# A change to a kernel

A Trainium2 kernel in Tile. Each change is traced through the code before it is run; then its result is given, and at the end why.

## The inputs

From the reference program:

~~~python
D_MODEL = 2048
BATCH = 1
SEQ = 256
DEPTH = 1
RWKV_WIDTH = D_MODEL // 2
RWKV_HEAD_DIM = 64
RWKV_HEADS = RWKV_WIDTH // RWKV_HEAD_DIM
DECAY_LORA = max(32, int(round(1.8 * RWKV_WIDTH ** 0.5 / 32)) * 32)
AAA_LORA = max(32, int(round(1.8 * RWKV_WIDTH ** 0.5 / 32)) * 32)
GATE_LORA = max(32, int(round(0.6 * RWKV_WIDTH ** 0.8 / 32)) * 32)
RWKV_COLS = 3 * RWKV_WIDTH + DECAY_LORA + AAA_LORA + GATE_LORA
RWKV_SPLITS = (RWKV_WIDTH, 2 * RWKV_WIDTH, 3 * RWKV_WIDTH,
               3 * RWKV_WIDTH + DECAY_LORA, 3 * RWKV_WIDTH + DECAY_LORA + AAA_LORA)
GN_EPS = 64e-5
L2_EPS = 1e-12
POOL_WIDTH = D_MODEL // 2
POOL_WINDOWS = (2, 4, 8, 16)
POOL_GROUPS = len(POOL_WINDOWS)
POOL_GROUP_DIM = POOL_WIDTH // POOL_GROUPS
IN_COLS = RWKV_COLS + POOL_WIDTH + 2 * D_MODEL
IN_SPLITS = (RWKV_COLS, RWKV_COLS + POOL_WIDTH, RWKV_COLS + POOL_WIDTH + D_MODEL)
D_FF = int(math.ceil(8 * D_MODEL / 3 / 256)) * 256
MACARON_WEIGHT = 0.5
NORM_EPS = 1e-6
def setup_inputs(seed: int = 0) -> dict:
    key = jax.random.key(seed)
    ks = iter(jax.random.split(key, 40))
    L, D, W = DEPTH, D_MODEL, RWKV_WIDTH
    def nrm(shape, scale):
        return jax.random.normal(next(ks), shape, jnp.float32) * scale
    def gain(shape):
        return 1.0 + nrm(shape, 0.1)
    return {
        'x': nrm((BATCH, SEQ, D), 1.0),
        'ln_ffn1_pre': gain((L, D)),
        'ln_ffn1_post': gain((L, D)),
        'ffn1_gate': nrm((L, D, D_FF), D ** -0.5),
        'ffn1_up': nrm((L, D, D_FF), D ** -0.5),
        'ffn1_down': nrm((L, D_FF, D), D_FF ** -0.5),
        'ln_mix_pre': gain((L, D)),
        'ln_mix_post': gain((L, D)),
        'w_in': nrm((L, D, IN_COLS), D ** -0.5),
        'rwkv_mu': jax.random.uniform(next(ks), (L, RWKV_COLS), jnp.float32),
        'rwkv_w0': jax.random.uniform(next(ks), (L, W), jnp.float32, -6.0, -0.5),
        'rwkv_w2': nrm((L, DECAY_LORA, W), 0.1),
        'rwkv_a0': nrm((L, W), 0.3),
        'rwkv_a2': nrm((L, AAA_LORA, W), 0.1),
        'rwkv_g2': nrm((L, GATE_LORA, W), GATE_LORA ** -0.5),
        'rwkv_k_k': 0.85 + nrm((L, W), 0.1),
        'rwkv_k_a': gain((L, W)),
        'rwkv_r_k': nrm((L, RWKV_HEADS, RWKV_HEAD_DIM), 0.1),
        'rwkv_gn_w': gain((L, W)),
        'rwkv_gn_b': nrm((L, W), 0.01),
        'w_proj_a': nrm((L, W, D), W ** -0.5),
        'pool_w': nrm((L, POOL_GROUPS, POOL_GROUP_DIM, POOL_GROUP_DIM), POOL_GROUP_DIM ** -0.5),
        'pool_scale': gain((L, POOL_WIDTH)),
        'w_proj_b': nrm((L, POOL_WIDTH, D), POOL_WIDTH ** -0.5),
        'w_out': nrm((L, D, D), D ** -0.5),
        'ln_ffn2_pre': gain((L, D)),
        'ln_ffn2_post': gain((L, D)),
        'ffn2_gate': nrm((L, D, D_FF), D ** -0.5),
        'ffn2_up': nrm((L, D, D_FF), D ** -0.5),
        'ffn2_down': nrm((L, D_FF, D), D_FF ** -0.5),
    }
def setup_inputs(seed=0):
    import zlib
    import numpy as np
    out = dict(_drawn_inputs(seed))
    spreads = {}
    factors = {'rwkv_w2': 3.902, 'rwkv_gn_b': 8.0}
    for name, (base, spread) in spreads.items():
        noise = np.random.default_rng([zlib.crc32(name.encode()), seed]).standard_normal(out[name].shape)
        drawn = base * np.exp(spread * noise) if base else spread * noise
        out[name] = jnp.asarray(drawn.astype(out[name].dtype))
    for name, factor in factors.items():
        out[name] = (out[name] * factor).astype(out[name].dtype)
    return out
~~~

## The kernel

This version passes the check below. Parts that the changes do not touch are left out, as marked.

~~~python
import itertools
import math
from contextlib import ExitStack
import concourse.bass as bass
import concourse.tile as tile
from concourse import mybir
from concourse.masks import make_identity
F32 = mybir.dt.float32
F32R = mybir.dt.float32r
AF = mybir.ActivationFunctionType
ALU = mybir.AluOpType
AX = mybir.AxisListType
PSUM = bass.MemoryType.PSUM
P = 128
D = 2048
S = 256
DFF = 5632
NKD = D // P
NKF = DFF // P
W = 1024
NKW = W // P
HD = 64
C = 64
NCH = S // C
RCOLS = 3360
POOL_WINDOWS = (2, 4, 8, 16)
NORM_EPS = 1e-6
GN_EPS = 64e-5
DECAY_C = math.exp(-0.5)
W32_BUFS = 4
WS_BUFS = 5
BOOST = 2000
MM, MC = 0.2265, 0.12
NUNITS = 33
STAG = 10
TB = 4
ROWS = [("ln_mix_pre", 16), ("ln_ffn2_pre", 16), ("mu", 26), ("w0", 8), ("a0", 8),
        ("k_k", 8), ("k_a", 8)]
ROWS2 = [("r_k", 8), ("gn_w", 8), ("gn_b", 8), ("pool_scale", 8)]
class Block:
    def __init__(s, tc, ctx):
        s.tc = tc
        s.nc = nc = tc.nc
        E = ctx.enter_context
        s.n = 0
        s.cp = E(tc.tile_pool(name="cp", bufs=1))
        s.wp = E(tc.tile_pool(name="wp", bufs=3))
        s.up = E(tc.tile_pool(name="up", bufs=NUNITS))
        s.tp = E(tc.tile_pool(name="tp", bufs=TB))
        s.sp = E(tc.tile_pool(name="sp", bufs=4))
        s.dp = E(tc.tile_pool(name="dp", bufs=1, space=bass.MemoryType.DRAM))
        s.pm = E(tc.tile_pool(name="pm", bufs=4, space=PSUM))
        s.pt = E(tc.tile_pool(name="pt", bufs=4, space=PSUM))
        s.ident = s.const([P, P], "ident")
        make_identity(nc, s.ident)
        s.mhalf = s.const([P, 16], "mhalf")
        nc.gpsimd.memset(s.mhalf, -0.5)
    def nm(s, p):
        s.n += 1
        return f"{p}_{s.n}"
    def const(s, shape, name, dt=F32):
        return s.cp.tile(list(shape), dt, tag=name, name=name)
    def unit(s, shape=(P, 1024), dt=F32, p="u"):
        return s.up.tile(list(shape), dt, tag="u", name=s.nm(p))
    def tmp(s, p="t"):
        return s.tp.tile([P, 512], F32, tag="t", name=s.nm(p))
    def rtmp(s, p="r"):
        return s.tp.tile([P, 256], F32, tag="r", name=s.nm(p), bufs=3)
    def small(s, w, tag, bufs=4):
        return s.sp.tile([P, w], F32, tag=tag, name=s.nm(tag), bufs=bufs)
    def psum(s, p="pt"):
        return s.pt.tile([P, 512], F32, tag="pt", name=s.nm(p))
    def load_w(s, w, k0, nk, c0, cw, split=False):
# ... lines 74 to 76 left out
        for j in range(k0, k0 + nk, step):
            n = min(step, k0 + nk - j)
            w32 = s.wp.tile([P, 1024], F32, tag="w32", name=s.nm("w32"), bufs=W32_BUFS)
            wH = s.wp.tile([P, 1024], F32R, tag="wH", name=s.nm("wH"), bufs=WS_BUFS)
            wL = s.wp.tile([P, 1024], F32R, tag="wL", name=s.nm("wL"), bufs=WS_BUFS)
# ... lines 82 to 91 left out
    def split_w(s, fill):
        w32 = s.wp.tile([P, 1024], F32, tag="w32", name=s.nm("w32"), bufs=W32_BUFS)
        wH = s.wp.tile([P, 1024], F32R, tag="wH", name=s.nm("wH"), bufs=WS_BUFS)
        wL = s.wp.tile([P, 1024], F32R, tag="wL", name=s.nm("wL"), bufs=WS_BUFS)
        fill(w32.rearrange("p (a b) -> p a b", a=2))
        s.nc.scalar.copy(wH, w32)
        s.nc.vector.tensor_tensor(out=wL, in0=w32, in1=wH.bitcast(F32), op=ALU.subtract)
        return [t.rearrange("p (a b) -> p a b", a=2) for t in (wH, wL)]
    def mm3(s, ps, aH, aL, bH, bL, start, stop):
        nc = s.nc
        nc.tensor.matmul(ps, aH, bH, start=start, stop=False)
        nc.tensor.matmul(ps, aH, bL, start=False, stop=False)
        nc.tensor.matmul(ps, aL, bH, start=False, stop=stop)
    def gemm_tok(s, w, c0, at, KT, evac, lead=False, trail=False, first=False):
        pss = [s.pm.tile([P, 512], F32, tag="mm", name=s.nm("mm")) for _ in range(2)]
        def do(k, wH, wL, h):
            xH, xL = at(k)
            s.mm3(pss[h], xH[:, h * P:h * P + P], xL[:, h * P:h * P + P], wH, wL,
                  k == 0, k == KT - 1)
# ... lines 111 to 138 left out
    def tok_g(s, w, c0, at, KT, evac):
        pss = [s.pm.tile([P, 512], F32, tag="mm", name=s.nm("mm")) for _ in range(2)]
        for k0 in range(0, KT, 4):
            for k, wH, wL in s.load_w(w, k0, min(4, KT - k0), c0, 512):
                xH, xL = at(k)
                for h in range(2):
                    s.mm3(pss[h], xH[:, h * P:h * P + P], xL[:, h * P:h * P + P], wH, wL,
                          k == 0, k == KT - 1)
                    yield 3 * MM
        with s.tc.high_priority(offset=BOOST):
            for h in range(2):
                evac(h, pss[h])
    def pair_g(s, w, cols, at, KT, kh, evacs):
        pss = [[s.pm.tile([P, 512], F32, tag="mm", name=s.nm("mm")) for _ in range(2)]
               for _ in cols]
        for k0, k1 in ((0, kh), (kh, KT)):
            for i, c0 in enumerate(cols):
                for k, wH, wL in s.load_w(w, k0, k1 - k0, c0, 512):
                    xH, xL = at(k)
                    for h in range(2):
                        s.mm3(pss[i][h], xH[:, h * P:h * P + P], xL[:, h * P:h * P + P],
                              wH, wL, k == 0, k == KT - 1)
                        yield 3 * MM
            yield None
        for i in range(len(cols)):
            for h in range(2):
                evacs[i](h, pss[i][h])
    def ch_g(s, w, c0, cw, at, KT, evac, kstep):
        blocks = [(b, min(P, cw - b)) for b in range(0, cw, P)]
        banks = [s.pm.tile([P, 512], F32, tag="mm", name=s.nm("mc"))
                 for _ in range(0, len(blocks), 2)]
        for k0 in range(0, KT, kstep):
            for k, wH, wL in s.load_w(w, k0, min(kstep, KT - k0), c0, cw):
                xH, xL = at(k)
                for i, (b, m) in enumerate(blocks):
                    o = banks[i // 2][:m, i % 2 * S:i % 2 * S + S]
                    h_, l_ = wH[:, b:b + m], wL[:, b:b + m]
                    one = k == 0 and i % 2 == 0
                    for n, (lh, rh) in enumerate(((h_, xH), (l_, xH), (h_, xL))):
                        s.nc.tensor.matmul(o, lh, rh, start=one and n == 0,
                                           stop=k == KT - 1 and n == 2,
                                           skip_group_check=True)
                    yield 3 * MC
        with s.tc.high_priority(offset=BOOST):
            evac([bk.rearrange("p (i t) -> p i t", i=2) for bk in banks])
    def rstd(s, ss, n):
        nc = s.nc
        t = s.small(1, "rt", bufs=2)
        nc.vector.tensor_reduce(out=t, in_=ss, axis=AX.X, op=ALU.add)
        t2 = s.small(1, "rt2", bufs=2)
        nc.vector.tensor_scalar(out=t2, in0=t, scalar1=1.0 / n, scalar2=NORM_EPS,
                                op0=ALU.mult, op1=ALU.add)
        r = s.small(1, "rs", bufs=8)
        nc.gpsimd.tensor_tensor(out=r, in0=t2, in1=s.mhalf[:, :1], op=ALU.pow)
        return r
    def new_T(s, nu):
        return [(s.unit((P, 4, S), F32R, "xH"), s.unit((P, 4, S), F32R, "xL"))
                for _ in range(nu)]
    @staticmethod
    def T_at(T):
        return lambda k: (T[k // 4][0][:, k % 4], T[k // 4][1][:, k % 4])
    def transpose_split(s, src, T, j, h, gT=None):
        nc = s.nc
        ps = s.psum("tr").rearrange("p (k t) -> p k t", k=4)
# ... lines 203 to 216 left out
    def turn(s, T1, h, src):
        s.nc.vector.transpose(out=T1[:, h * 512:h * 512 + 512], in_=src)
    def shuffle_split(s, T1, T, j):
        nc = s.nc
        x32 = s.unit((P, 4, S), F32, "x32")
        src = T1.rearrange("p (h k j c) -> p h k j c", h=2, k=4, j=4)
        dst = x32.rearrange("p k (h i c) -> p h k i c", h=2, i=4)
        for i in range(4):
            for q in range(4):
                nc.scalar.copy(dst[q * 32:q * 32 + 32, :, :, i],
                               src[i * 32:i * 32 + 32, :, :, q])
        dH, dL = T[j]
        nc.scalar.copy(dH, x32)
        nc.vector.tensor_tensor(out=dL, in0=x32, in1=dH.bitcast(F32), op=ALU.subtract)
    def sumsq(s, src, acc):
        s.nc.scalar.activation(out=s.rtmp("junk").bitcast(mybir.dt.bfloat16), in_=src, func=AF.Square, accum_out=acc)
    def ffn(s, wg, wu, wd, uT, rs, gpost, resid, emit, reload, first=False):
        nc = s.nc
        hT = s.new_T(NKF // 4)
        at = s.T_at(uT)
# ... lines 237 to 239 left out
            def ev_g(h, ps):
                sg = s.tmp("sg")
                nc.scalar.activation(out=sg, in_=ps, func=AF.Sigmoid, scale=rs[h])
                nc.vector.scalar_tensor_tensor(out=sg, in0=ps, scalar=rs[h], in1=sg,
                                               op0=ALU.mult, op1=ALU.mult)
                sig[h] = sg
            def ev_u(h, ps):
                nc.vector.scalar_tensor_tensor(out=sig[h], in0=ps, scalar=rs[h], in1=sig[h],
                                               op0=ALU.mult, op1=ALU.mult)
                s.turn(T1, h, sig[h])
                if h == 1:
                    s.shuffle_split(T1, hT, b)
            s.gemm_tok(wg, b * 512, at, NKD, ev_g, lead=(b == 0), first=first and b == 0)
            s.gemm_tok(wu, b * 512, at, NKD, ev_u)
        s.post(wd, s.T_at(hT), NKF, gpost, 0.5, resid, emit, reload)
    def post(s, wd, at, KT, gpost, fac, resid, emit, reload):
        nc = s.nc
        gb = [s.unit(p="gb") for _ in range(2)]
        fg = [[s.unit(p="fg") for _ in range(2)] for _ in range(2)]
        ss = [s.small(4, "ss") for _ in range(2)]
        def cc_(u, c):
            return u[c // 2][:, (c % 2) * 512:(c % 2) * 512 + 512]
# ... lines 262 to 264 left out
        for c in range(4):
            def ev(h, ps):
# ... lines 267 to 283 left out
                nc.vector.tensor_scalar(out=r2, in0=ss[h][:, 3:4], scalar1=kf,
                                        scalar2=part[h], op0=ALU.mult, op1=ALU.add)
                r = s.small(1, "rs", bufs=8)
                nc.gpsimd.tensor_tensor(out=r, in0=r2, in1=s.mhalf[:, :1], op=ALU.pow)
                rr[h] = r
                for hh, q in ([(0, 0), (0, 1)] if h == 0 else
                              [(1, 0), (1, 1), (0, 2), (0, 3), (1, 2), (1, 3)]):
                    o = cc_(fg[hh], q)
# ... lines 292 to 294 left out
                    emit(hh, q, o)
            s.gemm_tok(wd, c * 512, at, KT, ev, trail=(c == 3))
    def next_pre(s, gT):
        uT = s.new_T(4)
        ss = [s.small(4, "ss2") for _ in range(2)]
        rs = [None, None]
        def emit(h, c, ap):
            s.transpose_split(ap, uT, c, h, gT)
            s.sumsq(ap, ss[h][:, c:c + 1])
            if c == 3:
                rs[h] = s.rstd(ss[h], D)
        return uT, rs, emit
    def setup_mixer(s, prm):
        nc = s.nc
        s.col = {}
        def load_rows(rows, name):
            n = sum(r for _, r in rows)
# ... lines 312 to 315 left out
            for nme, r in rows:
                offs.append((nme, o, r))
                if nme == "mu":
                    nc.sync.dma_start(out=t[o:o + 26, :P],
                                      in_=prm["mu"][:26 * P].rearrange("(k p) -> k p", p=P))
                    nc.sync.dma_start(out=t[o + 26:o + 27, :RCOLS - 26 * P],
                                      in_=prm["mu"][26 * P:].unsqueeze(0))
                    o += 27
                    continue
                nc.sync.dma_start(out=t[o:o + r, :P],
                                  in_=prm[nme].rearrange("(k p) -> k p", p=P))
                o += r
            ps = s.psum("pr")
            nc.tensor.transpose(ps[:, :P], t[:, :P], s.ident)
            ct = s.const([P, o], name)
            nc.vector.tensor_copy(ct, ps[:, :o])
            for nme, o, r in offs:
                s.col[nme] = ct[:, o:o + (27 if nme == "mu" else r)]
        load_rows(ROWS, "cols1")
        load_rows(ROWS2, "cols2")
        omu = s.const([P, 27], "omu")
        nc.vector.tensor_scalar(out=omu, in0=s.col["mu"], scalar1=-1.0, scalar2=1.0,
                                op0=ALU.mult, op1=ALU.add)
        s.col["omu"] = omu
        oka = s.const([P, 8], "oka")
        nc.vector.tensor_scalar(out=oka, in0=s.col["k_a"], scalar1=-1.0, scalar2=1.0,
                                op0=ALU.mult, op1=ALU.add)
        s.col["oka"] = oka
        m = s.mask = s.const([P, 2, C], "mask")
        nc.gpsimd.memset(m, 1.0)
# ... lines 346 to 351 left out
        nc.vector.tensor_reduce(out=s.dup, in_=s.ident.rearrange("p (b d g) -> p d b g", b=4, d=2),
                                axis=AX.XY, op=ALU.add)
        s.bones = s.const([P, P], "bones")
        nc.gpsimd.memset(s.bones, 0.0)
        for h in range(2):
            nc.gpsimd.memset(s.bones[h * 64:h * 64 + 64, h * 64:h * 64 + 64], 1.0)
        s.zb = s.const([P, 2, S + 16], "zb")
        nc.gpsimd.memset(s.zb[:, :, :16], 0.0)
# ... lines 360 to 362 left out
    def shift(s, ps, m, mc, outs):
        nc = s.nc
        n = len(outs)
        z = s.tmp("z").rearrange("p (i t) -> p i t", i=2)[:m, :n]
        nc.vector.tensor_tensor(out=z, in0=ps, in1=s.rsb[:m].unsqueeze(1)
                                .to_broadcast([m, n, S]), op=ALU.mult)
        for i, out in enumerate(outs):
            zm = s.zb[:m, i, 15:]
            nc.scalar.activation(out=zm[:, 1:], in_=z[:, i], func=AF.Copy,
                                 scale=s.col["mu"][:m, mc + i:mc + i + 1])
            nc.vector.scalar_tensor_tensor(out=out, in0=z[:, i],
                                           scalar=s.col["omu"][:m, mc + i:mc + i + 1],
                                           in1=zm[:, :S], op0=ALU.mult, op1=ALU.add)
    def mixer(s, prm, uT, rs, resid, emit, gpost, reload):
        nc = s.nc
        w_in = prm["w_in"]
        at = s.T_at(uT)
        s.rsb = s.const([P, S], "rsb")
        sgb0 = s.unit((P, 2, 512), F32, "sgb0")
        def ev_sig(dst):
            def ev(h, ps):
                nc.scalar.activation(out=dst(h), in_=ps, func=AF.Sigmoid, scale=rs[h])
            return ev
        GA, GB = RCOLS + W, RCOLS + W + D
        s.gemm_tok(w_in, GB, at, NKD, ev_sig(lambda h: sgb0[:, h]), lead=True)
        for h in range(2):
            t = s.tmp("rb")
            nc.vector.tensor_copy(t[:, :P], rs[h].to_broadcast([P, P]))
            ps = s.psum("rb")
            nc.tensor.transpose(ps[:, :P], t[:, :P], s.ident)
            nc.scalar.copy(s.rsb[:, h * P:h * P + P], ps[:, :P])
# ... lines 394 to 398 left out
        def halves(dst, r, lows):
            nc.scalar.copy(dst, r)
            for R in lows:
                nc.vector.tensor_tensor(out=dst[R], in0=r[R], in1=dst[R].bitcast(F32),
                                        op=ALU.subtract)
        def ev_l(banks):
# ... lines 405 to 407 left out
            s.shift(banks[1][:32, :1], 32, 26, [zu[:32]])
            for src, dst, f in ((lo, lz[0], AF.Tanh), (hi, lz[1], AF.Copy)):
                r = s.tmp("zr")[:, :S]
                for R in (lo, hi):
                    nc.scalar.activation(out=r[R], in_=zt[src], func=f)
                halves(dst, r, (hi,))
            r = s.tmp("zr")[:, :S]
            nc.scalar.activation(out=r, in_=zs, func=AF.Sigmoid)
            nc.scalar.copy(lz[2], r)
            nc.vector.tensor_tensor(out=lz[3], in0=r, in1=lz[2].bitcast(F32),
                                    op=ALU.subtract)
            r = s.tmp("zr")[:, :S]
            for b in range(4):
                nc.scalar.activation(out=r[b * 32:b * 32 + 32], in_=zu[:32], func=AF.Sigmoid)
            halves(lz[4], r, (slice(32, 64), slice(96, 128)))
        yT = [[s.unit((P, 4, S), F32R, n_) for n_ in ("yH", "yL")] for _ in range(2)]
        z = [{}, {}]
        def z_g(hf):
            for nme, zc in (("k", 1), ("v", 2), ("r", 0)):
                z[hf][nme] = s.unit((P, 4, S), F32, "z" + nme)
                for b in range(2):
                    c0 = zc * W + hf * 512 + b * 256
                    def ev_z(banks):
                        s.shift(banks[0], P, c0 // P,
                                [z[hf][nme][:, b * 2 + i] for i in range(2)])
                    yield from s.ch_g(w_in, c0, 256, at, NKD, ev_z, 8)
        def chain(hf):
            yield from s.rwkv(hf, z[hf], lz, prm, *yT[hf])
        pT = []
        def at_b(k):
            return pT[k // 2][0][:, k % 2], pT[k // 2][1][:, k % 2]
        msp = s.dp.tile([4, P, 2, 512], F32, tag="msp", name="msp")
        def b_g(c):
            if c == 0:
                sg = [sgb0[:, 0], sgb0[:, 1]]
            else:
                sg = [s.tmp("sgb"), s.tmp("sgb")]
                yield from s.tok_g(w_in, GB + c * 512, at, NKD, ev_sig(lambda h: sg[h]))
            def ev_pb(h, ps):
                nc.vector.tensor_tensor(out=sg[h], in0=ps, in1=sg[h], op=ALU.mult)
                nc.gpsimd.dma_start(out=msp[c, :, h], in_=sg[h])
            yield from s.tok_g(prm["w_proj_b"], c * 512, at_b, NKW, ev_pb)
        def p_g():
            mix = None
            for g, win in enumerate(POOL_WINDOWS):
                mxT = s.unit((P, 2, 2, S), F32R, "mxT")
                yield from s.pool_window(g, win, at, w_in, mxT)
                if g:
                    yield from s.pool_mix(g - 1, mix, prm["pool_w"], pT)
                mix = mxT
            yield from s.pool_mix(3, mix, prm["pool_w"], pT)
        sga = []
        def ga_g(c):
            sg = s.unit((P, 2, 512), F32, "sga")
            sga.append(sg)
            yield from s.tok_g(w_in, GA + c * 512, at, NKD, ev_sig(lambda h: sg[:, h]))
        def at_a(k):
            return yT[k // 4][0][:, k % 4], yT[k // 4][1][:, k % 4]
        mT = s.new_T(4)
        mbs = {}
        def ev_pa(c):
            def ev(h, ps):
                if h == 0:
                    mbs[c] = s.unit((P, 2, 512), F32, "mb")
                    nc.gpsimd.dma_start(out=mbs[c], in_=msp[c])
                sg = sga[c][:, h]
                nc.vector.tensor_tensor(out=sg, in0=ps, in1=sg, op=ALU.mult)
                nc.vector.tensor_tensor(out=sg, in0=sg, in1=mbs[c][:, h], op=ALU.add)
                s.transpose_split(sg, mT, c, h)
            return ev
        pair = s.pair_g(prm["w_proj_a"], (0, 512), at_a, NKW, 4, (ev_pa(0), ev_pa(1)))
        def rest():
            for c in range(3):
                yield from b_g(c)
            yield from z_g(1)
            yield from b_g(3)
            for c in range(4):
                yield from ga_g(c)
            for t in pair:
                if t is None:
                    return
                yield t
        def weave(steps, fill):
            need = 0
            for more in steps:
                need += more
                while need > 0:
                    need -= next(fill, need)
        with s.tc.manual_schedule(engines={mybir.EngineType.PE}):
            for _ in s.ch_g(w_in, 3 * W, 288, at, NKD, ev_l, 4):
                pass
            for g in (z_g(0), p_g()):
                for _ in g:
                    pass
            fill = rest()
            for hf in range(2):
                weave(chain(hf), fill)
            for _ in fill:
                pass
        for _ in pair:
            pass
        for c in range(2, 4):
            s.gemm_tok(prm["w_proj_a"], c * 512, at_a, NKW, ev_pa(c))
        s.post(prm["w_out"], s.T_at(mT), NKD, gpost, 1.0, resid, emit, reload)
    def pool_window(s, g, win, at, w_in, mxT):
        nc = s.nc
        def ev_b(banks):
            nc.vector.tensor_tensor(out=s.zb[:, :, 16:], in0=banks[0],
                                    in1=s.rsb.unsqueeze(1).to_broadcast([P, 2, S]),
                                    op=ALU.mult)
            for i in range(2):
# ... lines 519 to 521 left out
                while st < win:
                    nx = s.tmp("pl")[:, :S + 16]
                    lo = 16 - (win - 2 * st)
                    nc.vector.tensor_tensor(out=nx[:, lo:], in0=cur[:, lo:],
# ... lines 526 to 528 left out
                n = win - 1
                fx = s.small(16, "fx", bufs=1)[:, :n]
                nc.vector.tensor_tensor(out=fx, in0=cur[:, 16:16 + n], in1=s.rcp[:, :n],
                                        op=ALU.mult)
# ... lines 533 to 540 left out
                nc.vector.tensor_tensor(out=mxT[:, 1, i], in0=mx,
                                        in1=mxT[:, 0, i].bitcast(F32), op=ALU.subtract)
        yield from s.ch_g(w_in, RCOLS + g * 256, 256, at, NKD, ev_b, 8)
    def pool_mix(s, g, mxT, pool_w, pT):
        nc = s.nc
        yb = s.unit((P, 2, 2, S), F32R, "yb")
        def ev(banks):
            for i in range(2):
                ps = banks[0][:, i]
                sc = s.col["pool_scale"][:, 2 * g + i:2 * g + i + 1]
                nc.scalar.activation(out=yb[:, 0, i], in_=ps, func=AF.Copy, scale=sc)
                nc.vector.scalar_tensor_tensor(out=yb[:, 1, i], in0=ps, scalar=sc,
                                               in1=yb[:, 0, i].bitcast(F32),
                                               op0=ALU.mult, op1=ALU.subtract)
        yield from s.ch_g(pool_w[g], 0, 256, lambda k: (mxT[:, 0, k], mxT[:, 1, k]), 2, ev,
                          2)
        pT.append((yb[:, 0], yb[:, 1]))
    def rwkv(s, hf, z, lz, prm, yH, yL):
        nc = s.nc
        V, A, G, T = nc.vector, nc.scalar, nc.gpsimd, nc.tensor
        col = lambda nme, i: s.col[nme][:, hf * 4 + i:hf * 4 + i + 1]
        u4 = (P, 4, S)
        hs = slice(hf * 512, hf * 512 + 512)
        cs = lambda i: slice(i * P, (i + 1) * P)
        def reg(n, *shape):
            t = s.R[n]
            if len(shape) == 2:
                return t.rearrange("p (a b) -> p a b", a=shape[0])
            if len(shape) == 3:
                return t.rearrange("p (a b c) -> p a b c", a=shape[0], b=shape[1])
            if len(shape) == 4:
                return t.rearrange("p (a b c d) -> p a b c d", a=shape[0], b=shape[1],
                                   c=shape[2])
            return t
        ch = lambda t: t.rearrange("p i (c t) -> p i c t", c=NCH)
        fl = lambda t: t.rearrange("p i t -> p (i t)")
        gr = lambda t: t.rearrange("p i (c t) -> p (i c) t", c=NCH)
        def fill_l(t):
            for n, nme in enumerate(("w2", "a2")):
                for b in range(2):
                    G.dma_start(out=t[b * 64:b * 64 + 64, n], in_=prm[nme][:, hs])
        lwH, lwL = s.split_w(fill_l)
        def lora(ps, n, q):
            for i in range(2):
                o = cs(2 * q + i)
                T.matmul(ps[:, i], lwH[:, n, o], lz[n], start=True, stop=False)
                T.matmul(ps[:, i], lwL[:, n, o], lz[n], start=False, stop=True)
        sw = reg(0, 4, S)
        yield 4
        for q in range(2):
            ps = s.psum("pw").rearrange("p (i t) -> p i t", i=2)
            lora(ps, 0, q)
            for i in range(2):
                A.activation(out=sw[:, 2 * q + i], in_=ps[:, i], func=AF.Sigmoid,
                             bias=col("w0", 2 * q + i))
        a = reg(2, 4, S)
        for q in range(2):
            ps = s.psum("pa").rearrange("p (i t) -> p i t", i=2)
            lora(ps, 1, q)
            for i in range(2):
                A.activation(out=a[:, 2 * q + i], in_=ps[:, i], func=AF.Sigmoid,
                             bias=col("a0", 2 * q + i))
        pc = reg(4, 4, S)
        one = s.mask[:, 1, C - 1:].to_broadcast([P, C])
        for i in range(4):
            for c in range(0, S, C):
                V.tensor_tensor_scan(out=pc[:, i, c:c + C], data0=one, data1=sw[:, i, c:c + C],
                                     initial=0.0, op0=ALU.mult, op1=ALU.add)
        lam = reg(0, 4, S)
        ilam = reg(1, 4, S)
        A.activation(out=fl(lam), in_=fl(pc), func=AF.Exp, scale=-DECAY_C)
        A.activation(out=fl(ilam), in_=fl(pc), func=AF.Exp, scale=DECAY_C)
        E, O = slice(0, 64), slice(64, 128)
        t5 = (2, NCH, 2, C)
        BK = [reg(7, *t5), reg(8, *t5)]
        AR = [[reg(9, *t5), reg(10, *t5)], [reg(11, *t5), reg(12, *t5)]]
        EVs, ODs = reg(13, 4, NCH, C), reg(14, 4, NCH, C)
        Xrb = reg(5, 16, C)
        Xd = s.R[4][:, :512].rearrange("p (t g) -> p t g", g=16)
        Xo = s.R[4][:, 512:].rearrange("p (g t) -> p g t", g=16)
        BKt = [reg(1, *t5), reg(2, *t5)]
        k, v = z["k"], z["v"]
        vs = reg(10, 4, S)
        vp = lambda t: t.rearrange("p i (a b t) -> p (i a) b t", a=2, b=2)
        for b in range(2):
            A.copy(vp(vs)[:, :, b], vp(v)[:, :, 1 - b])
        for pr in range(2):
            yield 3
            pss = []
            for src in (v, vs):
                ps = s.psum("pV").rearrange("p (i c) -> p i c", i=4)
                for i in range(4):
                    T.transpose(ps[:, i], src[:, i, pr * P:pr * P + P], s.ident)
                pss.append(ps)
            for b in range(2):
                c = 2 * pr + b
                pe, po = pss[1 - b], pss[b]
                A.copy(EVs[O, :, c], pe[O, :, :64])
                A.copy(ODs[E, :, c], po[E, :, 64:])
        kk = reg(3, 4, S)
        sq = reg(4, 4, S)
        for i in range(4):
            A.activation(out=kk[:, i], in_=k[:, i], func=AF.Copy, scale=col("k_k", i))
        A.activation(out=fl(sq), in_=fl(kk), func=AF.Square)
        yield 3
        ps = s.psum("pn")
        for i in range(4):
            for h in range(2):
                T.matmul(ps[:, h * 8 + 2 * i:h * 8 + 2 * i + 2], sq[:, i, h * P:h * P + P],
                         s.bones[:, 0:P:64], start=True, stop=True)
        n1 = s.small(16, "n1", bufs=1)
        V.tensor_scalar(out=n1, in0=ps[:, :16], scalar1=1e-24, scalar2=None, op0=ALU.max)
        n2 = s.small(16, "n2", bufs=1)
        G.tensor_tensor(out=n2, in0=n1, in1=s.mhalf, op=ALU.pow)
        nb = reg(4, 16, 64)
        V.tensor_copy(nb, n2.unsqueeze(2).to_broadcast([P, 16, 64]))
        nbf = nb.rearrange("p a b -> p (a b)")
        yield 8
        for q in range(2):
            ps = s.psum("pk").rearrange("p (i t) -> p i t", i=2)
            for i in range(2):
                for h in range(2):
                    o = h * 512 + (2 * q + i) * P
                    T.transpose(ps[:, i, h * P:h * P + P], nbf[:, o:o + P], s.ident)
            V.tensor_tensor(out=kk[:, 2 * q:2 * q + 2], in0=kk[:, 2 * q:2 * q + 2], in1=ps,
                            op=ALU.mult)
        k2 = reg(5, 4, S)
        for i in range(4):
            A.activation(out=k2[:, i], in_=a[:, i], func=AF.Identity, scale=col("k_a", i),
                         bias=col("oka", i))
        V.tensor_tensor(out=fl(k2), in0=fl(k2), in1=fl(k), op=ALU.mult)
        r = z["r"]
        qb = reg(6, 4, S)
        for i in range(4):
            V.scalar_tensor_tensor(out=qb[:, i], in0=r[:, i], scalar=col("r_k", i),
                                   in1=k2[:, i], op0=ALU.mult, op1=ALU.mult)
        lc = s.small(16, "lc", bufs=1)
        V.tensor_copy(lc, gr(lam)[:, :, C - 1])
        lc4 = lc.rearrange("p (i c) -> p i c", i=4)
        V.tensor_tensor(out=fl(a), in0=fl(kk), in1=fl(a), op=ALU.mult)
        for q in range(2):
            i2 = slice(2 * q, 2 * q + 2)
            for h, R in ((0, E), (1, O)):
                g8 = lambda t, sl: t[R, :, :, sl].rearrange("p i c t -> p (i c) t")
                V.tensor_tensor(out=g8(BK[q], h), in0=gr(a[R, i2]), in1=gr(ilam[R, i2]),
                                op=ALU.mult)
                V.tensor_tensor(out=g8(BK[q], 1 - h), in0=gr(k2[R, i2]), in1=gr(ilam[R, i2]),
                                op=ALU.mult)
                aa = g8(AR[q][h], 0)
                V.scalar_tensor_tensor(out=aa[:, :, 1:], in0=gr(kk[R, i2])[:, :, 1:],
                                       scalar=-1.0, in1=gr(lam[R, i2])[:, :, :C - 1],
                                       op0=ALU.mult, op1=ALU.mult)
                V.tensor_scalar(out=aa[:, :, :1], in0=gr(kk[R, i2])[:, :, :1], scalar1=-1.0,
                                scalar2=None, op0=ALU.mult)
                V.tensor_tensor(out=g8(AR[q][h], 1), in0=gr(r[R, i2]), in1=gr(lam[R, i2]),
                                op=ALU.mult)
        for t in (yH, yL):
            A.copy(t[:, 0, :1], s.ident[:, :1])
        mb = s.mask.unsqueeze(1)
        for q in range(2):
            ar, bk = AR[q], BK[q]
            for i in range(2):
                g4 = slice(8 * q + 4 * i, 8 * q + 4 * i + 4)
                yield ((16, 0), (3, 4))[q][i]
                pAs = [s.psum("pA").rearrange("p (c j t) -> p c j t", c=NCH, j=2)
                       for _ in range(2)]
                for c in range(NCH):
                    for h, R in ((0, E), (1, O)):
                        T.matmul(pAs[h][:, c], bk[R, i, c], ar[h][R, i, c], start=True,
                                 stop=True)
                for h, R, RK in ((0, E, O), (1, O, E)):
                    ps = pAs[h]
                    for o in (0, 32):
                        A.copy(Xd[h * 64 + o:h * 64 + o + 32, :, g4]
                               .rearrange("p t g -> p g t"),
                               ps[h * 64 + o:h * 64 + o + 32, :, 0, o:o + 32])
                    A.copy(Xo[h * 64:h * 64 + 32, g4], ps[h * 64:h * 64 + 32, :, 0, 32:])
                    V.tensor_tensor(out=Xrb[R, g4], in0=ps[R, :, 1],
                                    in1=mb[R, :, 1].to_broadcast([64, NCH, C]), op=ALU.mult)
                    V.tensor_tensor(out=ar[h][RK, i], in0=ps[RK],
                                    in1=mb[RK].to_broadcast([64, NCH, 2, C]), op=ALU.mult)
            yield (5, 4)[q]
            pBs = [s.psum("pB").rearrange("p (i c t) -> p i c t", i=2, c=NCH)
                   for _ in range(2)]
            for i in range(2):
# ... lines 726 to 733 left out
        for q in range(2):
            pb = s.psum("pb").rearrange("p (i t) -> p i t", i=2)
            for i in range(2):
                T.matmul(pb[:, i], s.bones, qb[:, 2 * q + i], start=True, stop=True)
            V.tensor_tensor(out=qb[:, 2 * q:2 * q + 2], in0=pb, in1=v[:, 2 * q:2 * q + 2],
                            op=ALU.mult)
        G.memset(EVs[E, :, 0], 0.0)
        G.memset(ODs[O, :, 0], 0.0)
        wt = reg(3, 32, 32)
        tw = s.R[0][:, :512].rearrange("p (s t) -> p s t", s=16)
        V.transpose(out=wt, in_=Xd.unsqueeze(2).to_broadcast([P, 32, 2, 16]))
        G.memset(tw, 0.0)
        for d in range(2):
            A.copy(s.R[0][:, d:512:34], s.dup[:, d:d + 1].to_broadcast([P, 16]))
        for kq in range(31):
            n, m = kq // 2 + 1, 31 - kq
            pr = s.rtmp("pr")[:, :n * m].rearrange("p (a b) -> p a b", a=n)
            V.tensor_tensor(out=pr, in0=wt[:, kq + 1:, kq].unsqueeze(1).to_broadcast([P, n, m]),
                            in1=tw[:, :n, kq:kq + 1].to_broadcast([P, n, m]), op=ALU.mult)
            V.tensor_tensor(out=tw[:, :n, kq + 1:], in0=tw[:, :n, kq + 1:], in1=pr,
                            op=ALU.add)
        tt = reg(7, 16, C)
        t11 = s.R[3][:, :512].rearrange("p (s g) -> p s g", g=16)
        td = s.R[3][:, 512:].rearrange("p (g t) -> p g t", g=16)
        m1 = s.R[0][:, 512:].rearrange("p (g t) -> p g t", g=16)
        V.transpose(out=t11, in_=tw)
        V.transpose(out=td, in_=t11.rearrange("p s g -> p g s"))
        for b in (1, 3, 0, 2):
            R = slice(b * 32, b * 32 + 32)
            o = (b % 2) * 32
            A.copy(tt[R, :, o:o + 32], td[R])
        for h in range(2):
            G.memset(tt[h * 64 + 32:h * 64 + 64, :, :32], 0.0)
        yield 42
        ps = s.psum("pM").rearrange("p (g t) -> p g t", g=16)
        for g in range(16):
            for h in range(2):
                T.matmul(ps[h * 64 + 32:h * 64 + 64, g],
                         Xo[h * 64:h * 64 + 32, g],
                         t11[h * 64:h * 64 + 32, :, g], start=True, stop=True)
        A.copy(m1[32:64], ps[32:64])
        V.tensor_copy(m1[96:128], ps[96:128])
        yield 3.5
        ps = s.psum("pX").rearrange("p (g t) -> p g t", g=16)
        for g in range(16):
            for h in range(2):
                R = slice(h * 64 + 32, h * 64 + 64)
                T.matmul(ps[h * 64:h * 64 + 32, g], m1[R, g], tt[R, g, 32:64],
                         start=True, stop=True)
        A.copy(tt[0:32, :, 32:64], ps[0:32])
        V.tensor_copy(tt[64:96, :, 32:64], ps[64:96])
        def fill_g(t):
            G.dma_start(out=t[:, 0], in_=prm["g2"][:P, hs])
            for b in range(4):
                G.dma_start(out=t[b * 32:b * 32 + 32, 1], in_=prm["g2"][P:, hs])
        gH, gL = s.split_w(fill_g)
        A.copy(gH[64:, 1], gL[64:, 1].bitcast(F32))
        yn = reg(3, 4, NCH, C)
        v4 = lambda ps: ps[:, :256].rearrange("p (i t) -> p i t", i=4)
        for c in range(NCH):
            yield 1.8 if c else 2.8
            pu = v4(s.psum("pU"))
            for i in range(4):
                for R, h, ev in ((E, 0, EVs), (O, 1, ODs)):
                    T.matmul(pu[R, i], AR[i // 2][h][:, i % 2, c, 0], ev[:, i, c],
                             start=True, stop=True)
            eo = ((c + 1) % 2) * 512
            ea_ = s.R[0][:, eo:eo + 512].rearrange("p (h i t) -> p h i t", h=2, i=4)
# ... lines 802 to 805 left out
            yield 1.6
            pa = v4(s.psum("pSa"))
            for i in range(4):
                for R in (E, O):
                    T.matmul(pa[R, i], tt[R, i * NCH + c], us[R, i], start=True, stop=True)
            V.tensor_copy(ea_[E, 0], pa[E])
            A.copy(ea_[O, 1], pa[O])
            yield 1.7
            if c < NCH - 1:
                pS = v4(s.psum("pS"))
                for i in range(4):
                    for R, h in ((E, 0), (O, 1)):
                        T.matmul(pS[R, i], BKt[i // 2][:, i % 2, c, h], ea_[:, h, i],
                                 start=True, stop=True)
                st = s.rtmp("st").rearrange("p (i t) -> p i t", i=4)
                for R, ev in ((E, EVs), (O, ODs)):
                    V.tensor_tensor(out=st[R], in0=pS[R], in1=ev[R, :, c], op=ALU.add)
                    V.tensor_tensor(out=ev[R, :, c + 1], in0=st[R],
                                    in1=lc4[R, :, c:c + 1].to_broadcast([64, 4, C]),
                                    op=ALU.mult)
            py = v4(s.psum("pY"))
            for i in range(4):
                for R, h, ev in ((E, 0, EVs), (O, 1, ODs)):
                    T.matmul(py[R, i], AR[i // 2][h][:, i % 2, c, 1], ev[:, i, c],
                             start=i == 0, stop=False, skip_group_check=True)
            for i in range(4):
                for R, h in ((E, 0), (O, 1)):
                    T.matmul(py[R, i], Xrb[R, i * NCH + c], ea_[R, h, i],
                             start=False, stop=i == 3, skip_group_check=True)
            s1 = s.small(4, "g1", bufs=2)
            V.tensor_reduce(out=s1, in_=py, axis=AX.X, op=ALU.add)
            V.tensor_scalar(out=s1, in0=s1, scalar1=1.0 / HD, scalar2=None, op0=ALU.mult)
            yc = yn[:, :, c]
            V.tensor_tensor(out=yc, in0=py, in1=s1.unsqueeze(2).to_broadcast([P, 4, C]),
                            op=ALU.subtract)
            ysq = s.rtmp("ysq").rearrange("p (i t) -> p i t", i=4)
            A.activation(out=ysq, in_=yc, func=AF.Square)
            s2 = s.small(4, "g2", bufs=2)
            V.tensor_reduce(out=s2, in_=ysq, axis=AX.X, op=ALU.add)
            V.tensor_scalar(out=s2, in0=s2, scalar1=1.0 / HD, scalar2=GN_EPS,
                            op0=ALU.mult, op1=ALU.add)
            s3 = s.small(4, "g3", bufs=2)
            G.tensor_tensor(out=s3, in0=s2, in1=s.mhalf[:, :4], op=ALU.pow)
            V.tensor_tensor(out=yc, in0=yc, in1=s3.unsqueeze(2).to_broadcast([P, 4, C]),
                            op=ALU.mult)
        yield 3
        pgs = []
        for q in range(2):
            pg = s.psum("pg").rearrange("p (i t) -> p i t", i=2)
            for i in range(2):
                o = cs(2 * q + i)
                s.mm3(pg[:, i], gH[:, 0, o], gL[:, 0, o], lz[2], lz[3], True, False)
                T.matmul(pg[:, i], gH[:, 1, o], lz[4], start=False, stop=True)
            pgs.append(pg)
        yield 5
        for q in range(2):
            pg = pgs[q]
            pt = s.psum("pT").rearrange("p (i t) -> p i t", i=2)
            for i in range(2):
                for c in range(NCH):
                    for R in (E, O):
                        T.matmul(pt[R, i, c * C:(c + 1) * C], yn[R, 2 * q + i, c],
                                 s.ident[R, R], start=True, stop=True)
            for i in range(2):
                ii = 2 * q + i
                V.scalar_tensor_tensor(out=qb[:, ii], in0=pt[:, i], scalar=col("gn_w", ii),
                                       in1=qb[:, ii], op0=ALU.mult, op1=ALU.add)
                V.scalar_tensor_tensor(out=qb[:, ii], in0=qb[:, ii], scalar=col("gn_b", ii),
                                       in1=pg[:, i], op0=ALU.add, op1=ALU.mult)
            A.copy(yH[:, 2 * q:2 * q + 2], qb[:, 2 * q:2 * q + 2])
            V.tensor_tensor(out=yL[:, 2 * q:2 * q + 2], in0=qb[:, 2 * q:2 * q + 2],
                            in1=yH[:, 2 * q:2 * q + 2].bitcast(F32), op=ALU.subtract)
def kernel_body(tc, x, ln_ffn1_pre, ln_ffn1_post, ffn1_gate, ffn1_up, ffn1_down,
                      ln_mix_pre, ln_mix_post, w_in, rwkv_mu, rwkv_w0, rwkv_w2, rwkv_a0,
                      rwkv_a2, rwkv_g2, rwkv_k_k, rwkv_k_a, rwkv_r_k, rwkv_gn_w, rwkv_gn_b,
                      w_proj_a, pool_w, pool_scale, w_proj_b, w_out, ln_ffn2_pre,
                      ln_ffn2_post, ffn2_gate, ffn2_up, ffn2_down, out):
    nc = tc.nc
    prm = dict(w_in=w_in[0], mu=rwkv_mu[0], w0=rwkv_w0[0], w2=rwkv_w2[0], a0=rwkv_a0[0],
               a2=rwkv_a2[0], g2=rwkv_g2[0], k_k=rwkv_k_k[0], k_a=rwkv_k_a[0],
               r_k=rwkv_r_k[0].rearrange("h d -> (h d)"), gn_w=rwkv_gn_w[0],
               gn_b=rwkv_gn_b[0], pool_w=pool_w[0], pool_scale=pool_scale[0],
               w_proj_a=w_proj_a[0], w_proj_b=w_proj_b[0], w_out=w_out[0],
               ln_mix_pre=ln_mix_pre[0], ln_ffn2_pre=ln_ffn2_pre[0])
    with ExitStack() as ctx:
        s = Block(tc, ctx)
        xs = [[s.unit(p="x") for _ in range(2)] for _ in range(2)]
        def at_tok(u):
            return lambda h, c: u[h][c // 2][:, (c % 2) * 512:(c % 2) * 512 + 512]
        for h in range(2):
            for c in range(4):
# ... lines 897 to 899 left out
        nc.sync.dma_start(out=gr, in_=ln_ffn1_pre[0].rearrange("(k p) -> k p", p=P))
        ps = s.psum("pg1")
        nc.tensor.transpose(ps[:, :16], gr, s.ident[:16, :16])
        g1 = s.const([P, 16], "g1")
# ... lines 904 to 908 left out
        s.setup_mixer(prm)
        uT2, rs2, pre2 = s.next_pre(s.col["ln_mix_pre"])
        xr = [[s.unit(p="xr") for _ in range(2)] for _ in range(2)]
        def load_to(dst, src):
            def f():
                for h in range(2):
                    for c in range(2):
                        nc.gpsimd.dma_start(out=dst[h][c],
                                            in_=src(h)[:, c * 1024:c * 1024 + 1024])
            return f
        hsp = s.dp.tile([2, 2, P, D], F32, tag="hsp", name="hsp")
        def emit1(h, c, ap):
            pre2(h, c, ap)
            nc.gpsimd.dma_start(out=hsp[0, h, :, c * 512:c * 512 + 512], in_=ap)
# ... lines 923 to 927 left out
        def emit2(h, c, ap):
            pre3(h, c, ap)
            nc.gpsimd.dma_start(out=hsp[1, h, :, c * 512:c * 512 + 512], in_=ap)
        s.mixer(prm, uT2, rs2, at_tok(h1), emit2, ln_mix_post[0],
                load_to(h1, lambda h: hsp[0, h]))
        def emit(h, c, ap):
            nc.sync.dma_start(out=out[0, h * P:h * P + P, c * 512:c * 512 + 512], in_=ap)
        s.ffn(ffn2_gate[0], ffn2_up[0], ffn2_down[0], uT3, rs3, ln_ffn2_post[0],
              at_tok(h2), emit, load_to(h2, lambda h: hsp[1, h]))
_INS = ["x", "ln_ffn1_pre", "ln_ffn1_post", "ffn1_gate", "ffn1_up", "ffn1_down", "ln_mix_pre",
# ... lines 938 to 941 left out
_OUTS = [((1, S, D), "float32")]
def kernel(**inputs):
# ... lines 944 to 950 left out
    for name in _INS:
        a = _np.ascontiguousarray(inputs[name])
        arrays[f"in_{name}_dram"] = a
        args.append(nc.dram_tensor(f"in_{name}_dram", a.shape, _mybir.dt.from_np(a.dtype),
                                   kind="ExternalInput").ap())
    for i, (shape, dtype) in enumerate(_OUTS):
        dt = _mybir.dt.from_np(_np.dtype(dtype))
        args.append(nc.dram_tensor(f"out_{i}_dram", shape, dt, kind="ExternalOutput").ap())
# ... lines 959 to 964 left out
~~~

## The check

Each version is built for the chip and then run in the instruction-level simulator with its race detector on. The run must end, and the outputs must be finite and agree with the reference within bounds. A version can fail by a data race, a semaphore race, a deadlock, NaN or inf, wrong values, a read of memory that it has not written, or a refusal by the build. The simulator fills memory that was never written with NaN and refuses most reads of bytes that still belong to an earlier tile. Tile gives a tile its slot at its first write; tiles of one tag take their slots in the order in which the code first writes them, while other ready work may be reordered; a deadlock over slots is found when the kernel is built. The race detector takes semaphore waits and drains, with what follows from them, as order. Queue order serves between TensorE's matmuls and transposes, except in the row-tile case below; on another engine it does not order a compute instruction's write after an earlier compute instruction's read, whatever the distance. It also counts as data races, when nothing orders them, two engines on one PSUM bank and 32-partition quadrant, reads included; two matmuls from different row tiles of one tiling mode into one bank and quadrant; and two Pool instructions in which different Q7 cores both read or both write the same 16 partitions, the cores being counted from each operand's start partition. A wait on an engine's compute instruction covers its earlier compute instructions. Most reads of SBUF or PSUM bytes last written under another tensor's name are refused, padding included.

## Change 1, to the kernel above

~~~diff
--- before.py
+++ after.py
@@ -437,12 +437,12 @@
         def at_b(k):
             return pT[k // 2][0][:, k % 2], pT[k // 2][1][:, k % 2]
         msp = s.dp.tile([4, P, 2, 512], F32, tag="msp", name="msp")
-        def b_g(c):
-            if c == 0:
-                sg = [sgb0[:, 0], sgb0[:, 1]]
-            else:
-                sg = [s.tmp("sgb"), s.tmp("sgb")]
-                yield from s.tok_g(w_in, GB + c * 512, at, NKD, ev_sig(lambda h: sg[h]))
+        sgb = {0: [sgb0[:, 0], sgb0[:, 1]]}
+        def gb_g(c):
+            sg = sgb[c] = [s.tmp("sgb"), s.tmp("sgb")]
+            yield from s.tok_g(w_in, GB + c * 512, at, NKD, ev_sig(lambda h: sg[h]))
+        def pb_g(c):
+            sg = sgb[c]
             def ev_pb(h, ps):
                 nc.vector.tensor_tensor(out=sg[h], in0=ps, in1=sg[h], op=ALU.mult)
                 nc.gpsimd.dma_start(out=msp[c, :, h], in_=sg[h])
@@ -455,6 +455,8 @@
                 if g:
                     yield from s.pool_mix(g - 1, mix, prm["pool_w"], pT)
                 mix = mxT
+            yield None
+            yield from gb_g(1)
             yield from s.pool_mix(3, mix, prm["pool_w"], pT)
         sga = []
         def ga_g(c):
@@ -477,10 +479,14 @@
             return ev
         pair = s.pair_g(prm["w_proj_a"], (0, 512), at_a, NKW, 4, (ev_pa(0), ev_pa(1)))
         def rest():
-            for c in range(3):
-                yield from b_g(c)
+            yield from pg
+            yield from pb_g(0)
+            yield from pb_g(1)
             yield from z_g(1)
-            yield from b_g(3)
+            yield from gb_g(2)
+            yield from pb_g(2)
+            yield from gb_g(3)
+            yield from pb_g(3)
             for c in range(4):
                 yield from ga_g(c)
             for t in pair:
@@ -496,7 +502,8 @@
         with s.tc.manual_schedule(engines={mybir.EngineType.PE}):
             for _ in s.ch_g(w_in, 3 * W, 288, at, NKD, ev_l, 4):
                 pass
-            for g in (z_g(0), p_g()):
+            pg = p_g()
+            for g in (z_g(0), iter(pg.__next__, None)):
                 for _ in g:
                     pass
             fill = rest()
@@ -585,6 +592,12 @@
                 o = cs(2 * q + i)
                 T.matmul(ps[:, i], lwH[:, n, o], lz[n], start=True, stop=False)
                 T.matmul(ps[:, i], lwL[:, n, o], lz[n], start=False, stop=True)
+        k, v = z["k"], z["v"]
+        kk = reg(3, 4, S)
+        sq = reg(5, 4, S)
+        for i in range(4):
+            A.activation(out=kk[:, i], in_=k[:, i], func=AF.Copy, scale=col("k_k", i))
+        A.activation(out=fl(sq), in_=fl(kk), func=AF.Square)
         sw = reg(0, 4, S)
         yield 4
         for q in range(2):
@@ -619,7 +632,19 @@
         Xd = s.R[4][:, :512].rearrange("p (t g) -> p t g", g=16)
         Xo = s.R[4][:, 512:].rearrange("p (g t) -> p g t", g=16)
         BKt = [reg(1, *t5), reg(2, *t5)]
-        k, v = z["k"], z["v"]
+        yield 2.5
+        ps = s.psum("pn")
+        for i in range(4):
+            for h in range(2):
+                T.matmul(ps[:, h * 8 + 2 * i:h * 8 + 2 * i + 2], sq[:, i, h * P:h * P + P],
+                         s.bones[:, 0:P:64], start=True, stop=True)
+        n1 = s.small(16, "n1", bufs=1)
+        V.tensor_scalar(out=n1, in0=ps[:, :16], scalar1=1e-24, scalar2=None, op0=ALU.max)
+        n2 = s.small(16, "n2", bufs=1)
+        G.tensor_tensor(out=n2, in0=n1, in1=s.mhalf, op=ALU.pow)
+        nb = reg(9, 16, 64)
+        V.tensor_copy(nb, n2.unsqueeze(2).to_broadcast([P, 16, 64]))
+        nbf = nb.rearrange("p a b -> p (a b)")
         vs = reg(10, 4, S)
         vp = lambda t: t.rearrange("p i (a b t) -> p (i a) b t", a=2, b=2)
         for b in range(2):
@@ -637,25 +662,7 @@
                 pe, po = pss[1 - b], pss[b]
                 A.copy(EVs[O, :, c], pe[O, :, :64])
                 A.copy(ODs[E, :, c], po[E, :, 64:])
-        kk = reg(3, 4, S)
-        sq = reg(4, 4, S)
-        for i in range(4):
-            A.activation(out=kk[:, i], in_=k[:, i], func=AF.Copy, scale=col("k_k", i))
-        A.activation(out=fl(sq), in_=fl(kk), func=AF.Square)
-        yield 3
-        ps = s.psum("pn")
-        for i in range(4):
-            for h in range(2):
-                T.matmul(ps[:, h * 8 + 2 * i:h * 8 + 2 * i + 2], sq[:, i, h * P:h * P + P],
-                         s.bones[:, 0:P:64], start=True, stop=True)
-        n1 = s.small(16, "n1", bufs=1)
-        V.tensor_scalar(out=n1, in0=ps[:, :16], scalar1=1e-24, scalar2=None, op0=ALU.max)
-        n2 = s.small(16, "n2", bufs=1)
-        G.tensor_tensor(out=n2, in0=n1, in1=s.mhalf, op=ALU.pow)
-        nb = reg(4, 16, 64)
-        V.tensor_copy(nb, n2.unsqueeze(2).to_broadcast([P, 16, 64]))
-        nbf = nb.rearrange("p a b -> p (a b)")
-        yield 8
+        yield 5.5
         for q in range(2):
             ps = s.psum("pk").rearrange("p (i t) -> p i t", i=2)
             for i in range(2):
@@ -701,7 +708,7 @@
             ar, bk = AR[q], BK[q]
             for i in range(2):
                 g4 = slice(8 * q + 4 * i, 8 * q + 4 * i + 4)
-                yield ((16, 0), (3, 4))[q][i]
+                yield ((18, 0), (3, 4))[q][i]
                 pAs = [s.psum("pA").rearrange("p (c j t) -> p c j t", c=NCH, j=2)
                        for _ in range(2)]
                 for c in range(NCH):
@@ -764,7 +771,7 @@
             A.copy(tt[R, :, o:o + 32], td[R])
         for h in range(2):
             G.memset(tt[h * 64 + 32:h * 64 + 64, :, :32], 0.0)
-        yield 42
+        yield 44
         ps = s.psum("pM").rearrange("p (g t) -> p g t", g=16)
         for g in range(16):
             for h in range(2):
~~~

### Trace

1. The diff, hunk by hunk.
   - `b_g(c)` becomes `gb_g(c)` (gate GEMM, two `tmp` tiles of tag "t", two "mm" banks) and `pb_g(c)` (w_proj_b GEMM, product, DMA to `msp`). The dict `sgb` carries the tiles.
   - `p_g` gains `yield None` and `gb_g(1)` before `pool_mix(3)`.
   - `rest()` starts with `yield from pg`, then pb 0, pb 1, z 1, gb 2, pb 2, gb 3, pb 3.
   - The prologue runs `iter(pg.__next__, None)`.
   - `rwkv`: `kk` (R3) and `sq` (now R5) move to the start. The "pn" matmuls, `n1`, `n2` and `nb` (now R9) move before `vs`.
   - Yields change: 2.5 and 5.5 replace 3 and 8, 16 becomes 18, 42 becomes 44.

2. Generator control. `iter(pg.__next__, None)` stops at the first None. `ch_g` yields `3 * MC` and `tok_g` yields `3 * MM`, both numbers, so the stop is exactly at the new `yield None`, after `pool_window(3)` and `pool_mix(2)`. The generator stays suspended and `rest()` resumes it. No second None follows, so `need -= next(fill, need)` never subtracts None, and `pair`'s None is still caught in `rest`. `pg` is assigned before `rest()` first runs.

3. Does `at_b` find four entries in `pT`? `pool_mix` appends after its `ch_g` ends. Entries 0 to 2 come in the prologue and entry 3 inside `yield from pg`, which ends before `pb_g(0)`. `pT[k // 2]` for k = 6, 7 therefore exists.

4. Closures. `sg` in `gb_g` is a local per call, and `ev_sig(lambda h: sg[h])` writes both halves after its GEMM. `sgb[0]` holds `sgb0`, written before the prologue by the `lead=True` GEMM. `pb_g(1)` finds `sgb[1]`, and 2 and 3 are each created just before use.

5. Tag "t", 4 buffers. `sgb[1]` takes two at the evacuation of `gb_g(1)` and holds them over `pool_mix(3)`, `pb_g(0)` and `pb_g(1)`. Does anything in that stretch need three more? `pool_mix` has no `tmp`, `pb_g(0)` uses `sgb0`, and the chain uses `rtmp` (tag "r") and `small`. `z_g(1)`, whose `shift` takes "z", comes after `pb_g(1)`, by when the multiplies and DMAs that release the pair are earlier in order. Then gb 2 and pb 2 hold one pair, and gb 3 and pb 3 the next. Two pairs are four slots, so no cycle arises.

6. PSUM. `gb_g(1)` uses two "mm" banks, `pool_mix(3)` one, each `pb_g` two, and `z_g` one at a time, out of four. Each evacuation depends only on matmuls already issued and on operands written earlier. "pn" takes one "pt" bank of four and is read only by `n1`, before the two "pV" banks.

7. The sharpest new access: `k, v = z["k"], z["v"]` now runs before the first yield of the chain. For hf = 0, `z_g(0)` has finished in the prologue. For hf = 1, has `z_g(1)` been traced by the end of `chain(0)`? The fill costs before it: gb 1 is 16·2·0.6795 = 21.7, pool_mix(3) is 2·0.36 = 0.7, pb 0 and pb 1 are 10.9 each, 44.2 in all. Each `ch_g` in `z_g` costs 16·0.36 = 5.76, so k is done near 55.7, v near 67.3, r near 78.8. The printed yields of `chain(0)` add to 4 + 2.5 + 6 + 5.5 + 18 + 5 + 3 + 4 + 4 + 44 + 3.5 + 8.2 + 6.4 + 6.8 + 3 + 5 = 128.9. The evacuation of k is traced well before `chain(1)` opens, so `kk` reads written bytes.

8. Register R3. `kk` is written at the start. Between that and its last read, the printed writes go to R0 (`sw`, `lam`), R2 (`a`), R4 (`pc`), R1, R10, R13 and R14. None is R3; the next R3 write is `wt`, after AR. For hf = 1, `kk` overwrites `yn` of hf 0, whose last reads are the "pT" matmuls, earlier in the code. Tile adds the wait.

9. R5 and R9. `sq` in R5 is read by "pn", and `k2` overwrites R5 afterwards. In hf = 1 the previous R5 content is `Xrb`, last read by `py` in `chain(0)`. `nb` in R9 is read by the "pk" transposes, and `AR[0][0]` is first written after them. `vs` sits in R10, so it does not meet `nb`. R4 now holds only `pc`, then `Xd` and `Xo`; `lam` and `ilam` read `pc` before the copies, and the copies write exactly the rows later read.

10. Operands. `n2` is still a Pool op on SBUF only, `n1` reads one PSUM operand, and `sq` and `bones` are F32 matmul operands in SBUF as before. The Trainium skill's PSUM page gives Pool no PSUM access, and none is asked for.

11. Unit slots, 33 of tag "u". `s.R` and `lz` are set in left-out lines, so the total cannot be formed outright. A comparison can be made. Let r be the units of R. In the old order, at the end of `z_g(1)`: uT 8, yb 4, yT 4, z1 3, R r, so 19 + r once `v` of half 0 is released. In the new order, when the fourth yb is first written: uT 8, yb 4, mxT 1, sgb0 1, v 1, yT 4, R r, again 19 + r; k and r of half 0 have been released by readers earlier in order. At the new end of `z_g(1)`, mxT and sgb0 are gone, leaving 19 + r. The peak does not grow. Whether a left-out line makes `s.R` share a tile with `sgb0` is not visible. Such sharing would matter, since `pb_g(0)` now runs near 22 to 33 of the fill.

12. Weight slots. `lwH` and `lwL` are still consumed right after the yield of 4, and `gH` and `gL` are held over the same yields as before. `fill` now supplies gb 1 first, whose `load_w` tiles are used and released in PE order.

13. DRAM `msp`. Each `msp[c, :, h]` is written once in `pb_g(c)`, all before `ev_pa` is traced, so the reload has a writer before it.

14. Weighing. No printed line gives a fault. The riskiest new access is `kk` of half 1 reading `z["k"]` before any yield, closed by the printed yields of `chain(0)` drawing 128.9 of fill against 78.8 needed. The remaining doubt is the unit tag, which stands at an equal peak, and the unseen `s.R`. The forecast is that the check is met.

Verdict before the run: it passes the check (chance of passing: 80 in 100).

### Result

The version passed the check. It also gave the right result on a Trainium2 chip.

## Why change 1 passed

A near version read memory that it had not written, or went out of bounds:

~~~text
RuntimeError: Attempt to read data for sbuf tensor zr_1585_9374 (id: 1455) accessed memory that's potentially conflicting with
  - zv_1160_6398 (line 64, 
~~~

From that version to this one:

~~~diff
--- before.py
+++ after.py
@@ -483,7 +483,7 @@
             yield from pb_g(0)
             yield from pb_g(1)
+            yield from z_g(1)
             yield from gb_g(2)
             yield from pb_g(2)
-            yield from z_g(1)
             yield from gb_g(3)
             yield from pb_g(3)
@@ -595,5 +595,5 @@
         k, v = z["k"], z["v"]
         kk = reg(3, 4, S)
-        sq = reg(4, 4, S)
+        sq = reg(5, 4, S)
         for i in range(4):
             A.activation(out=kk[:, i], in_=k[:, i], func=AF.Copy, scale=col("k_k", i))
@@ -643,5 +643,5 @@
         n2 = s.small(16, "n2", bufs=1)
         G.tensor_tensor(out=n2, in0=n1, in1=s.mhalf, op=ALU.pow)
-        nb = reg(4, 16, 64)
+        nb = reg(9, 16, 64)
         V.tensor_copy(nb, n2.unsqueeze(2).to_broadcast([P, 16, 64]))
         nbf = nb.rearrange("p a b -> p (a b)")
@@ -663,5 +663,5 @@
                 A.copy(EVs[O, :, c], pe[O, :, :64])
                 A.copy(ODs[E, :, c], po[E, :, 64:])
-        yield 4.5
+        yield 5.5
         for q in range(2):
             ps = s.psum("pk").rearrange("p (i t) -> p i t", i=2)
@@ -709,5 +709,5 @@
             for i in range(2):
                 g4 = slice(8 * q + 4 * i, 8 * q + 4 * i + 4)
-                yield ((16, 0), (3, 4))[q][i]
+                yield ((18, 0), (3, 4))[q][i]
                 pAs = [s.psum("pA").rearrange("p (c j t) -> p c j t", c=NCH, j=2)
                        for _ in range(2)]
@@ -772,5 +772,5 @@
         for h in range(2):
             G.memset(tt[h * 64 + 32:h * 64 + 64, :, :32], 0.0)
-        yield 42
+        yield 44
         ps = s.psum("pM").rearrange("p (g t) -> p g t", g=16)
         for g in range(16):
~~~

The weakest point is `z_g(1)` supplying k, v and r to `chain(1)`. `yield 3 * MC` stands inside `for i, (b, m)`, so a 256-column `ch_g` is worth 16·2·0.36 = 11.52 and each of k, v, r 23.04.

In the passing order, `gb_g(1)` 21.744, `pool_mix` 1.44 and two `pb_g` of 10.872 come first, 44.93 in all. So k, v, r are complete at 67.97, 91.01 and 114.05, inside the 128.9 that the printed yields of `chain(0)` draw.

The near version put `gb_g(2)` and `pb_g(2)` ahead of `z_g(1)`: k, v, r complete at 100.58, 123.62 and 146.66. Its `chain(0)` draws only 125.9 (123.9 in printed yields), and `chain(1)` another 17 before `qb` reads `r[:, i]`, about 142.9. The first r block is evacuated at 135.1, the second not.

The message fits: `zr_1585` was read where bytes still belonged to `zv_1160`, by its number and line 64 (`unit`) likely half 0's v. The rule comes from the code and the check: most reads of bytes never written under a tile's name are refused. The changes `yield 5.5`, `18` and `44` add 6 before that read, which alone would reach only about 148.9 (not run); moving `z_g(1)` gives the real margin. Moving `sq` from R4 to R5 mends another fault, which the message does not report: in the near version `pc` overwrites R4 before the "pn" matmuls read `sq`.

The trace in hindsight. Step 7 decided it: it named the supply of `z_g(1)` and compared it with what `chain(0)` draws.

Several of its counts are false. "each `ch_g` in `z_g` costs 16·0.36 = 5.76" should be 11.52; "pool_mix(3) is 2·0.36 = 0.7" should be 1.44; "44.2 in all" is 44.93; "near 55.7", "67.3" and "78.8" are 67.97, 91.01 and 114.05.

Step 14 repeats "78.8 needed"; it is 114.05.

Step 11: "near 22 to 33" is 23.2 to 34.1. Step 8: "None is R3" and "the next R3 write is `wt`" are false; the "pk" loop writes `kk` in place first. Its list of writes also leaves out R5 to R9, R11 and R12, which are written before the last read of `kk`.

Step 11 counts "yT 4" at both moments, but the tiles of `yT[1]` are first written in `chain(1)`, later than either, so it is 2 and both sums are 17 + r; they stay equal. Step 11 rested on left-out lines for `s.R`; the pass settles that the slots sufficed.

To carry over. When interleaved generators are reordered and one fills tiles that the other reads, recount the work per yield from the loop that holds the yield, then compare each tile's completion with its first read.
